# A change to a kernel

A Trainium2 kernel in raw Bass for eight cores. Each change is traced through the code before it is run; then its result is given, and at the end why.

## The inputs

From the reference program:

~~~python
D_MODEL = 1024
BATCH = 16
SEQ = 2048
DEPTH = 1
CTX_LEN = 256
GRID_W = 64
D_FOURIER = 512
N_FOURIER_GROUPS = 4
FOURIER_GROUP = D_FOURIER // N_FOURIER_GROUPS
D_RET = 512
N_RET_HEADS = 4
RET_HEAD_DIM = D_RET // N_RET_HEADS
D_MIX = D_FOURIER + D_RET
IN_SPLITS = (D_FOURIER, 2 * D_FOURIER, 2 * D_FOURIER + D_RET,
             2 * D_FOURIER + 2 * D_RET, 2 * D_FOURIER + 3 * D_RET)
D_IN = 2 * D_FOURIER + 4 * D_RET
RET_CHUNK = 128
ROPE_BASE = 10000.0
QK_SCALE = RET_HEAD_DIM ** -0.5
EPS = 1e-6
def setup_inputs(seed: int = 0) -> dict:
    key = jax.random.key(seed)
    ks = jax.random.split(key, 16)
    n = jax.random.normal
    base_gamma = 1.0 - 2.0 ** (-5.0 - np.arange(N_RET_HEADS, dtype=np.float32))
    base_logit = jnp.asarray(np.log(base_gamma / (1.0 - base_gamma)), jnp.float32)
    return {
        "x": n(ks[0], (BATCH, SEQ, D_MODEL), jnp.float32),
        "c": n(ks[1], (BATCH, D_MODEL), jnp.float32),
        "ctx": n(ks[2], (BATCH, CTX_LEN, D_MODEL), jnp.float32),
        "c_ctx": n(ks[3], (D_MODEL,), jnp.float32),
        "w_ada": n(ks[4], (DEPTH, D_MODEL, 3 * D_MODEL), jnp.float32) * (0.5 * D_MODEL ** -0.5),
        "b_ada": n(ks[5], (DEPTH, 3 * D_MODEL), jnp.float32) * 0.01,
        "g_pre": 1.0 + 0.02 * n(ks[6], (DEPTH, D_MODEL), jnp.float32),
        "g_post": 1.0 + 0.02 * n(ks[7], (DEPTH, D_MODEL), jnp.float32),
        "w_in": n(ks[8], (DEPTH, D_MODEL, D_IN), jnp.float32) * D_MODEL ** -0.5,
        "w_fourier": n(ks[9], (DEPTH, N_FOURIER_GROUPS, FOURIER_GROUP, FOURIER_GROUP), jnp.float32) * FOURIER_GROUP ** -0.5,
        "decay_logit": base_logit[None, None, :] + 0.05 * n(ks[10], (DEPTH, 2, N_RET_HEADS), jnp.float32),
        "ret_gn_gain": 1.0 + 0.02 * n(ks[11], (DEPTH, D_RET), jnp.float32),
        "w_out": n(ks[12], (DEPTH, D_MIX, D_MODEL), jnp.float32) * D_MIX ** -0.5,
    }
~~~

## The kernel

This version passes the check below. Parts that the changes do not touch are left out, as marked.

~~~python
import numpy as np
from contextlib import ExitStack
import concourse.bass as bass
import concourse.mybir as mybir
from concourse.bass_utils import run_bass_kernel_spmd
F32 = mybir.dt.float32
BF16 = mybir.dt.bfloat16
I32 = mybir.dt.int32
ALU = mybir.AluOpType
ACTF = mybir.ActivationFunctionType
N_CORES = 8
NB = 2
L = 2048
D = 1024
LC = 256
NT = L // 128
QK_SCALE = 128.0 ** -0.5
EPS = 1e-6
TOT = 205 * 1024
def host_consts():
    c = {}
    c["c_ident"] = np.eye(128, dtype=np.float32)
# ... lines 23 to 33 left out
    K = np.zeros((16, 4, 2, 2, 16, 4))
# ... lines 35 to 39 left out
    KE = np.zeros((16, 4, 2, 2, 16))
# ... lines 41 to 54 left out
    COS = np.concatenate([cosr, cosr, cosc, cosc], axis=1)
    SIN = np.concatenate([-sinr, sinr, -sinc, sinc], axis=1)
    c["c_cos"] = COS.reshape(NT, 128, 128).transpose(1, 0, 2).reshape(128, NT * 128).astype(np.float32)
    c["c_sin"] = SIN.reshape(NT, 128, 128).transpose(1, 0, 2).reshape(128, NT * 128).astype(np.float32)
    m = np.arange(128)
    diff = m[None, :] - m[:, None]
# ... lines 61 to 70 left out
CONST_SHAPES = {"c_ident": [128, 128], "c_R1": [128, 2048], "c_M": [128, 288], "c_CS": [128, 256],
                "c_cos": [128, 2048], "c_sin": [128, 2048], "c_pn": [128, 256], "c_idx": [128, 8]}
class Sems:
    def __init__(self, nc, stack, counted):
        self.nc, self.stack, self.counted = nc, stack, counted
        self.handle, self.total, self.value = {}, {}, {}
    def sem(self, name):
        if name not in self.handle:
            self.handle[name] = self.stack.enter_context(self.nc.semaphore("s_" + name))
            self.total[name] = 0
        return self.handle[name]
    def up(self, *event, by=1):
        h = self.sem(event[0])
        self.total[event[0]] += by
        assert event not in self.value, event
        self.value[event] = self.total[event[0]]
        return h
    def at(self, event):
        return 1 if self.counted is None else self.counted[event]
class Queue:
    def __init__(self, e, s):
        self.e, self.s, self.had = e, s, {}
    def wait_ge(self, *events):
        for event in events:
            if event is None:
                continue
            h, v = self.s.sem(event[0]), self.s.at(event)
            if self.had.get(event[0], 0) < v:
                self.had[event[0]] = v
                self.e.wait_ge(h, v)
class Banks:
    def __init__(self):
        self.freed_by = {}
    def take(self, k, *event):
        was = self.freed_by.get(k)
        self.freed_by[k] = event
        return was
class Mem:
    def __init__(self, nc, st):
        def din(name, shape):
            return nc.dram_tensor(name, shape, F32, kind="ExternalInput").ap()
# ... lines 112 to 125 left out
        self.out = nc.dram_tensor("out", [NB, L, D], F32, kind="ExternalOutput").ap()
        self.gg_scr = nc.dram_tensor("gg_scr", [NB, 128, D], F32).ap()
        R = st.enter_context(nc.sbuf_tensor("R", [128, TOT // 2], BF16))
        self.R, self.R32, self.RI = R, R.bitcast(F32), R.bitcast(I32)
        self.ps = [st.enter_context(nc.psum_tensor("ps%d" % i, [128, 512], F32)) for i in range(8)]
        self.psb = [p.bitcast(BF16) for p in self.ps]
        v16, v32 = self.v16, self.v32
        self.off = 0
        take = self.take
# ... lines 135 to 176 left out
        self.R1 = v16(o_R1, 2048).rearrange("p (r c) -> p r c", r=16)
        self.COS = v16(o_COS, 2048).rearrange("p (t d) -> p t d", t=NT)
        self.SIN = v16(o_SIN, 2048).rearrange("p (t d) -> p t d", t=NT)
        self.identf = v32(o_identf, 128)
        self.pn = v32(o_pn, 256)
# ... lines 182 to 197 left out
        self.norm = {}
        for key, base, n_xt, tile in (("x0", P0, 8, 4), ("x1", P0 + 37504, 4, 4)):
            self.norm[key] = self.norm_bufs(base, n_xt)
        self.off = P0 + 40448
        o_hTc = take(8 * 256 * 2)
        self.hTc = v16(o_hTc, 2048).rearrange("p (k n) -> p k n", k=8)
        self.ckf, self.ckb, self.cv = [[v16(P0 + 32768 + 2048 * i + 1024 * t, 512) for t in range(2)]
                                       for i in range(3)]
        self.norm["c0"] = self.norm["c1"] = self.norm_bufs(self.off, 2)
        self.WADG = v16(o_BIG + 49152, 8 * 1024).rearrange("p (k c) -> p k c", k=8)
        self.bg_rep = v32(P0 + 16384, 1024)
        self.gp_rep = v32(P0 + 20480, 1024)
        self.ggt = v32(P0 + 24576, 1024)
        self.srep = v16(P0 + 28672, 2048).rearrange("p (k b m) -> p k b m", k=8, b=2)
        self.off = P0
        self.U = [v16(take(1024), 512) for _ in range(2)]
        self.X = [v16(take(1024), 512) for _ in range(4)]
        self.Xs = v16(take(16384), 8192).rearrange("p (k c) -> p k c", k=16)
        self.Yt = [v16(take(2 * 16 * 66 * 2), 2 * 16 * 66).rearrange("p (s q j) -> p s q j", s=2, q=16)
                   for _ in range(4)]
        assert self.off <= TOT
        self.off = P0
        o_qkv0 = take(16 * 384 * 2)
        self.qkv = [v16(o_qkv0, 16 * 384).rearrange("p (t c) -> p t c", t=16),
                    v16(o_WINF, 16 * 384).rearrange("p (t c) -> p t c", t=16)]
        o_t1 = take(4096)
        o_t2 = take(4096)
        self.t1 = v16(o_t1, 2048).rearrange("p (t a d) -> p t a d", t=8, a=2)
        self.t2 = v16(o_t2, 2048).rearrange("p (t a d) -> p t a d", t=8, a=2)
        self.KF = v16(o_t1, 2048).rearrange("p (c d) -> p c d", c=16)
        self.KB = v16(o_t2, 2048).rearrange("p (c d) -> p c d", c=16)
        self.PT = v16(o_t2, 2048).rearrange("p (c n) -> p c n", c=16)
        self.Sf = v16(take(4096), 2048).rearrange("p (c e) -> p c e", c=16)
        self.Sb = v16(take(4096), 2048).rearrange("p (c e) -> p c e", c=16)
        self.sg = [v16(take(4096), 2048), v16(o_WINF + 12288, 2048)]
        self.st = [v32(take(512), 128) for _ in range(4)]
        self.q3 = v16(take(16 * 384 * 2), 16 * 384).rearrange("p (c n) -> p c n", c=16)
        self.kT = v16(take(4096), 2048).rearrange("p (c n) -> p c n", c=16)
        self.bn = v32(take(16 * 6 * 4), 96).rearrange("p (c s) -> p c s", c=16)
        self.rvar, self.rtA, self.rtB, self.rrs = [self.small(16) for _ in range(4)]
        self.O = v16(take(4096), 2048).rearrange("p (c e) -> p c e", c=16)
        self.mean, self.nb = self.small(16), self.small(16)
        assert self.off <= TOT
        self.off = P0
        self.GG = v32(take(4096), 1024)
        self.y = [v32(take(4096), 1024) for _ in range(8)]
        self.oss = [v32(take(32), 8) for _ in range(2)]
        self.ovar, self.otA, self.otB = [self.small(4) for _ in range(3)]
        self.ors = [self.small(4) for _ in range(2)]
        assert self.off <= P0 + 37504
    def take(self, nbytes):
        o = self.off
        self.off += (nbytes + 63) // 64 * 64
        return o
    def v16(self, o, n):
        return self.R[:, o // 2: o // 2 + n]
    def v32(self, o, n):
        return self.R32[:, o // 4: o // 4 + n]
    def vi(self, o, n):
        return self.RI[:, o // 4: o // 4 + n]
    def small(self, n):
        o = self.take(4 * n)
        return self.v32(o, n), self.vi(o, n)
    def norm_bufs(self, base, n_xt):
        self.off = base
        b = {"xt": [self.v32(self.take(4096), 1024) for _ in range(n_xt)]}
        b["xn"] = [self.v16(self.take(2048), 1024) for _ in range(2)]
        b["junk"] = [self.v16(self.take(2048), 1024) for _ in range(2)] if n_xt == 8 else b["xn"]
        b["ssq"] = [self.v32(self.take(16), 4) for _ in range(2)]
        b["var"], b["tA"], b["tB"] = [self.small(4) for _ in range(3)]
        b["rs"] = [self.v32(self.take(16), 4) for _ in range(2)]
        assert self.off <= TOT
        return b
    def W(self, ic, c0, c1):
        if c1 <= 1024:
            return self.WINF[:, ic, c0:c1]
        return self.WINR[:, ic, c0 - 1024:c1 - 1024]
def n_groups(key):
    return (4, 4) if key[0] == "x" else (1, 2)
def hT_bank(key, g):
    return 0 if key[0] == "c" else 4 * (g % 2)
def sp_program(q, s, M):
    dma = q.e.dma_start
    def norm_loads(key, src):
        n_g, nt = n_groups(key)
        bufs = M.norm[key]
        ring = len(bufs["xt"]) // nt
        for g in range(n_g):
            for t in range(nt):
                slot = nt * (g % ring) + t
                if g >= ring:
                    q.wait_ge(("xn%d" % (t % 2), key, g - ring, t))
                elif key == "x1":
                    q.wait_ge(("OT", 0, 3, 3))
                elif key[0] == "c":
                    q.wait_ge(("xT", "x0", 3, 3))
                    if key == "c1":
                        q.wait_ge(("xn%d" % (t % 2), "c0", g, t))
                dma(out=bufs["xt"][slot], in_=src[(g * nt + t) * 128:(g * nt + t + 1) * 128, :]).then_inc(
                    s.up("x%d" % slot, key, g, t, by=16), 16)
    for out, in_ in ((M.identf, M.cd["c_ident"]), (M.pn, M.cd["c_pn"]), (M.idx, M.cd["c_idx"]),
                     (M.dl, M.dl_d.partition_broadcast(128)), (M.cT, M.cT_d), (M.bT, M.bT_d),
                     (M.gpre, M.gpre_d), (M.gn, M.gn_d)):
        dma(out=out, in_=in_).then_inc(s.up("small", s.total.get("small", 0), by=16), 16)
    def shuffles(b):
        for r in range(16):
            q.wait_ge(("X", b, r))
            dma(out=M.Xs[8 * r:8 * r + 8, :, :], in_=M.X[r % 4]).then_inc(s.up("shuf%d" % (r % 4), b, r, by=16), 16)
    norm_loads("x0", M.x[0])
    norm_loads("c0", M.ctx[0])
    shuffles(0)
    norm_loads("c1", M.ctx[1])
    q.wait_ge(("G", 0, 3, 3))
    dma(out=M.bg_rep, in_=M.bgate_d.partition_broadcast(128)).then_inc(s.up("gvec", 0, by=16), 16)
    dma(out=M.gp_rep, in_=M.gpost_d.partition_broadcast(128)).then_inc(s.up("gvec", 1, by=16), 16)
    for b in range(NB):
        q.wait_ge(("gg", b, 1))
        dma(out=M.gg_scr[b], in_=M.ggt).then_inc(s.up("ggw", b, by=16), 16)
    for b in range(NB):
        dma(out=M.out[b], in_=M.x[b]).then_inc(s.up("xcopy%d" % b, b, by=16), 16)
        q.wait_ge(("ggw", b), ("l1q", b, 3, 15), ("rot", b, 3, 1), ("st", b, 3, 14))
        dma(out=M.GG, in_=M.gg_scr[b]).then_inc(s.up("ggr", b, by=16), 16)
        if b == 0:
            norm_loads("x1", M.x[1])
            shuffles(1)
    for b in range(NB):
        for t in range(NT):
            q.wait_ge(("oy%d" % (t % 8), b, t))
    q.wait_ge(("ggw", 1))
def pool_program(q, s, M):
    e, dma = q.e, q.e.dma_start
    for out, in_ in ((M.ident, M.cd["c_ident"]), (M.Mbf, M.cd["c_M"]), (M.CSbf, M.cd["c_CS"]),
                     (M.COS, M.cd["c_cos"].rearrange("p (t d) -> p t d", t=NT)),
                     (M.SIN, M.cd["c_sin"].rearrange("p (t d) -> p t d", t=NT)),
                     (M.wfbf, M.wf_d.rearrange("g c d -> c g d"))):
        dma(out=out, in_=in_).then_inc(s.up("const", s.total.get("const", 0), by=16), 16)
    wada_v = M.wada_d.rearrange("(k p) c -> p k c", p=128)
    win_v = M.win_d.rearrange("(k p) c -> p k c", p=128)
    for k in range(8):
        dma(out=M.WADA[:, k, :], in_=wada_v[:, k, 0:2048]).then_inc(s.up("wada", k, by=16), 16)
    def load_WINF(b):
        dma(out=M.WINF, in_=win_v[:, :, 0:1024]).then_inc(s.up("winf", b, by=16), 16)
    load_WINF(0)
    dma(out=M.R1, in_=M.cd["c_R1"].rearrange("p (r c) -> p r c", r=16)).then_inc(s.up("r1", by=16), 16)
    q.wait_ge(("x7", "x0", 3, 3))
    pieces = []
    for h in range(4):
        for i in range(3):
            pieces.append((1024 + 512 * i + h * 128, 128, h * 384 + 128 * i))
    pieces.append((2560, 512, 1536))
    for i, (src, n, to) in enumerate(pieces):
        dma(out=M.WINR[:, :, to:to + n], in_=win_v[:, :, src:src + n]).then_inc(s.up("winr", i, by=16), 16)
    for k in range(8):
        dma(out=M.WADG[:, k, :], in_=wada_v[:, k, 2048:3072]).then_inc(s.up("wadg", k, by=16), 16)
    for b in range(NB):
        for h in range(4):
            if h == 3:
                q.wait_ge(("rgate", b, 3, 3))
                dma(out=M.WOUT, in_=M.wout_d.rearrange("(k p) c -> p k c", p=128)).then_inc(s.up("wout", b, by=16), 16)
            def norm_even(h):
                q.wait_ge(("nb", b, h), ("O", b, h, 15))
                for c in range(0, 16, 2):
                    ins = e.tensor_scalar(out=M.O[:, c, :], in0=M.O[:, c, :], scalar1=M.rrs[0][:, c:c + 1],
                                          scalar2=M.nb[0][:, c:c + 1], op0=ALU.mult, op1=ALU.add)
                    ins.then_inc(s.up("On0", b, h, c), 1)
            for c in range(15):
                q.wait_ge(("st", b, h, c))
                if c == 0 and (b, h) != (0, 0):
                    q.wait_ge(("out", b, h - 1, 15) if h else ("out", b - 1, 3, 15))
                if c == 0 and h == 0 and b == 1:
                    q.wait_ge(("G", 1, 3, 3))
                e.tensor_copy(out=M.Sf[:, c + 1, :], in_=M.st[1 - c % 2])
                e.tensor_copy(out=M.Sb[:, 14 - c, :], in_=M.st[3 - c % 2]).then_inc(s.up("Sbf", b, h, c), 1)
                if h and c == 0:
                    norm_even(h - 1)
        norm_even(3)
        if b + 1 < NB:
            q.wait_ge(("OT", b, 3, 3), ("out", b, 3, 15), ("l1", b, 3, 15), ("rot", b, 3, 1))
            load_WINF(b + 1)
        q.wait_ge(("xcopy%d" % b, b))
        for t in range(NT):
            q.wait_ge(("yn", b, t))
            dma(out=M.out[b, t * 128:(t + 1) * 128, :], in_=M.y[t % 8], accum_op=ALU.add).then_inc(
                s.up("oy%d" % (t % 8), b, t, by=16), 16)
def pe_program(q, s, M):
    e, bank = q.e, Banks()
    ps, psb, W = M.ps, M.psb, M.W
    def norm(key, hook=None):
        n_g, nt = n_groups(key)
        for g in range(n_g):
            bo = hT_bank(key, g)
            for k in range(4):
                q.wait_ge(bank.take(bo + k, "hT%d" % (k % 2), key, g, 2 * k + 1))
            if key == "x0" and g == 0:
                q.wait_ge(("const", 80))
            for t in range(nt):
                q.wait_ge(("xn%d" % (t % 2), key, g, t))
                xn = M.norm[key]["xn"][t % 2]
                for ic in range(8):
                    ins = e.transpose(out=psb[bo + ic // 2][:, (ic % 2) * 512 + t * 128:(ic % 2) * 512 + (t + 1) * 128],
                                      in_=xn[:, ic * 128:(ic + 1) * 128], identity=M.ident)
                ins.then_inc(s.up("xT", key, g, t), 1)
            if hook and g == 0:
                hook()
    def ada():
        q.wait_ge(("siluT",), ("wada", 7))
        q.wait_ge(bank.take(4, "ada"))
        for jc in range(16):
            for ic in range(8):
                ins = e.matmul(ps[4][:, jc * 3:jc * 3 + 3], M.WADA[:, ic, jc * 128:(jc + 1) * 128],
                               M.siluT[:, ic * 3:ic * 3 + 3], start=ic == 0, stop=ic == 7)
        ins.then_inc(s.up("adaP"), 1)
    def fourier(b):
        q.wait_ge(("winf", b), ("r1",), ("hT0", "x%d" % b, 3, 5), ("hT1", "x%d" % b, 3, 7))
        def fproj(r):
            q.wait_ge(bank.take(r % 2, "U", b, r))
            for ic in range(8):
                ins = e.matmul(ps[r % 2][:, :], M.hT[:, ic, r:2048:16], W(ic, 0, 512), start=ic == 0, stop=ic == 7)
            ins.then_inc(s.up("fproj", b, r), 1)
        def st1(r):
            q.wait_ge(("U", b, r))
            q.wait_ge(bank.take(2 + r % 2, "X", b, r))
            e.matmul(ps[2 + r % 2][:, :], M.R1[:, r, :], M.U[r % 2], start=True, stop=True).then_inc(
                s.up("st1", b, r), 1)
        def fgate(k):
            g, tg, pg = k // 4, k % 4, 4 + k % 2
            q.wait_ge(bank.take(pg, "sf", b, k))
            for ic in range(8):
                ins = e.matmul(ps[pg][:, :], W(ic, 512 + g * 128, 512 + (g + 1) * 128),
                               M.hT[:, ic, tg * 512:(tg + 1) * 512], start=ic == 0, stop=ic == 7)
            ins.then_inc(s.up("fgate", b, k), 1)
        def E():
            q.wait_ge(bank.take(0, "YE", b))
            for g in range(4):
                ins = e.matmul(ps[0][:, g * 32:(g + 1) * 32], M.Xs[:, 0, g * 128:(g + 1) * 128], M.Mbf[:, 256:288],
                               start=True, stop=True)
            ins.then_inc(s.up("Ep", b), 1)
        def S2(g):
            for kq in range(4):
                q.wait_ge(bank.take(4 + kq, "Y", b, g, kq))
                for kk in range(4):
                    c0 = 0 if kq or kk else 128
                    ins = e.matmul(ps[4 + kq][:, kk * 128:(kk + 1) * 128],
                                   M.Xs[:, kq * 4 + kk, g * 128:(g + 1) * 128], M.Mbf[:, c0:c0 + 128],
                                   start=True, stop=True)
                ins.then_inc(s.up("S2", b, g, kq), 1)
        def G(g):
            q.wait_ge(("Y", b, g, 3), ("YE", b))
            for lp in range(4):
                q.wait_ge(bank.take(lp, "G", b, g, lp))
                q0, mir = 8 * (lp % 2), lp // 2
                e.matmul(ps[lp][:, :], M.ABm[:, g, 0, :], M.Yt[g][:, 0, q0:q0 + 8, mir:mir + 64],
                         start=True, stop=False)
                e.matmul(ps[lp][:, :], M.ABm[:, g, 1 + mir, :], M.Yt[g][:, 1, q0:q0 + 8, mir:mir + 64],
                         start=False, stop=True).then_inc(s.up("Gp", b, g, lp), 1)
# ... lines 453 to 494 left out
    def gate():
        q.wait_ge(("wadg", 7), ("srep", 1))
        for b in range(NB):
            for half in range(2):
                bk = 1 + b * 2 + half
                q.wait_ge(bank.take(bk, "gg", b, half))
                for ic in range(8):
                    ins = e.matmul(ps[bk][:, :], M.srep[:, ic, b, :], M.WADG[:, ic, half * 512:half * 512 + 512],
                                   start=ic == 0, stop=ic == 7)
                ins.then_inc(s.up("ggp", b, half), 1)
# ... lines 505 to 539 left out
    def l2(b, h):
        qkv = M.qkv[h % 2]
        q.wait_ge(("S0c", b, h))
        for cg in range(5):
# ... lines 544 to 552 left out
            if cg >= 1:
                for cc in range(4):
                    c = (cg - 1) * 4 + cc
                    k = 4 + c % 4
                    q.wait_ge(("PT", b, h, cg - 1), ("Sbf", b, h, 14))
                    q.wait_ge(bank.take(k, "O", b, h, c))
                    e.matmul(ps[k][:, 0:128], M.PT[:, c, :], qkv[:, c, 256:384], start=True, stop=False)
# ... lines 560 to 563 left out
    def tail(b, h):
        yield
        for cg in range(4):
            k = cg % 2
            q.wait_ge(("On0", b, h, cg * 4 + 2), ("On1", b, h, cg * 4 + 3))
            q.wait_ge(bank.take(k, "OT", b, h, cg))
            for cc in range(4):
                ins = e.transpose(out=psb[k][:, cc * 128:(cc + 1) * 128], in_=M.O[:, cg * 4 + cc, :], identity=M.ident)
            ins.then_inc(s.up("OTp", b, h, cg), 1)
            yield
    def out(b):
        q.wait_ge(("wout", b), ("OT", b, 3, 3))
        for t in range(NT):
            for half in range(2):
                k = (t % 4) * 2 + half
                q.wait_ge(bank.take(k, "osq", b, t, half))
                for kc in range(8):
                    ins = e.matmul(ps[k][:, :], M.mixT[:, kc, t * 128:(t + 1) * 128],
                                   M.WOUT[:, kc, half * 512:(half + 1) * 512], start=kc == 0, stop=kc == 7)
                ins.then_inc(s.up("oP", b, t, half), 1)
# ... lines 584 to 605 left out
    def adv(g, n):
        for _ in range(n):
            next(g, None)
    for _ in proj(0):
# ... lines 610 to 612 left out
        for _ in rot(h):
            adv(nxt, 4)
        end = tail(h - 1) if h >= 1 else iter(())
        for k, _ in enumerate(l1(h)):
            if k in (0, 12, 13, 14, 15):
                next(end, None)
        for _ in end:
            pass
        for _ in l2(h):
            adv(nxt, 1)
        for _ in nxt:
            pass
    for _ in tail(3):
        pass
def act_program(q, s, M):
    e = q.e
    ps, psb = M.ps, M.psb
    def act(out, in_, func, **kw):
        return e.activation(out=out, in_=in_, func=func, **kw)
    def norm(key, hook=None):
        n_g, nt = n_groups(key)
        bufs, row = M.norm[key], (int(key[1]) if key[0] == "x" else 2)
        ring = len(bufs["xt"]) // nt
        dst = M.hT if key[0] == "x" else M.hTc
        def squares(g):
            if ring == 1 and g:
                q.wait_ge(("xT", key, g - 1, nt - 1))
            elif key == "c1":
                q.wait_ge(("xT", "c0", 0, 1))
            for t in range(nt):
                slot = nt * (g % ring) + t
                q.wait_ge(("x%d" % slot, key, g, t))
                if g * nt + t >= 2:
                    q.wait_ge(("ssq", key, g * nt + t - 2))
                act(bufs["junk"][t % 2], bufs["xt"][slot], ACTF.Square,
                    accum_out=bufs["ssq"][g % 2][:, t:t + 1]).then_inc(s.up("ssq", key, g * nt + t), 1)
        def scale(g):
            q.wait_ge(("rs", key, g))
            for t in range(0, nt, 2):
                before = (g, t - 2) if t else (g - 1, nt - 2) if g else None
                if before:
                    q.wait_ge(("xT", key, *before))
                act(bufs["xn"][0], bufs["xt"][nt * (g % ring) + t], ACTF.Copy,
                    scale=bufs["rs"][g % 2][:, t:t + 1]).then_inc(s.up("xn0", key, g, t), 1)
        def evict(g):
            bo = hT_bank(key, g)
            q.wait_ge(("xT", key, g, nt - 1), ("aff",))
            for ic in (0, 1, 4, 5):
                src = psb[bo + ic // 2][:, (ic % 2) * 512:(ic % 2) * 512 + nt * 128]
                act(dst[:, ic, g * nt * 128:(g + 1) * nt * 128], src, ACTF.Identity, scale=M.aT[:, ic, row:row + 1],
                    bias=M.shT[:, ic, row:row + 1]).then_inc(s.up("hT0", key, g, ic), 1)
        if ring == 2:
            squares(0)
            for g in range(n_g):
                scale(g)
                if g + 1 < n_g:
                    squares(g + 1)
                if g == 0 and hook:
                    hook()
                evict(g)
        else:
            for g in range(n_g):
                squares(g)
                scale(g)
                evict(g)
    def ada():
        act(M.siluT, M.cT, ACTF.Silu).then_inc(s.up("siluT"), 1)
    def fourier(b):
        def sf(k):
            q.wait_ge(("fgate", b, k))
            act(M.mixT[:, k // 4, k % 4 * 512:(k % 4 + 1) * 512], ps[4 + k % 2][:, :],
                ACTF.Silu).then_inc(s.up("sf", b, k), 1)
        if b:
            for t in range(8, 16):
                q.wait_ge(("oy%d" % (t % 8), b - 1, t))
        for r in range(16):
            q.wait_ge(("st1", b, r))
            if r >= 4:
                q.wait_ge(("shuf%d" % (r % 4), b, r - 4))
            act(M.X[r % 4], ps[2 + r % 2][:, :], ACTF.Copy).then_inc(s.up("X", b, r), 1)
            if r >= 4:
                sf(r - 4)
        for k in range(12, 16):
            sf(k)
        q.wait_ge(("Ep", b))
        for g in range(4):
            act(M.Yt[g][:, :, :, 64], ps[0][:, g * 32:(g + 1) * 32].rearrange("p (s q) -> p s q", s=2),
                ACTF.Copy).then_inc(s.up("YE", b) if g == 3 else s.up("YE_", b, g), 1)
        for g in range(4):
            for kq in range(4):
                q.wait_ge(("S2", b, g, kq))
                act(M.Yt[g].rearrange("p s q j -> p (s q) j")[:, :, kq * 16:(kq + 1) * 16].rearrange(
                        "p a (k j) -> p a k j", k=4),
                    ps[4 + kq].rearrange("p (k a j) -> p a k j", k=4, a=32), ACTF.Copy).then_inc(
                        s.up("Y", b, g, kq), 1)
    def context(b):
        norm("c%d" % b)
        for t in range(2):
            q.wait_ge(("ckv", b, t))
            if b:
                q.wait_ge(("S0p", 0, 1))
            q.wait_ge(("G", 0, 3, 3))
            act(M.cv[t], ps[5 + 2 * t][:, :], ACTF.Copy).then_inc(s.up("cv", b, t), 1)
        for sd in range(2):
            q.wait_ge(("S0p", b, sd))
            act(M.S0[b][:, sd, :, :], ps[sd].rearrange("p (h e) -> p h e", h=4), ACTF.Copy).then_inc(
                s.up("S0", b, sd), 1)
    def proj(b, h):
        if h >= 2:
            q.wait_ge(("out", b, h - 2, 15), ("l1", b, h - 2, 15))
        elif h == 0 and b == 0:
            q.wait_ge(("ggp", 1, 1), ("ggw", 1), ("gg", 1, 1))
        for t in range(16):
            k = t % 4 if t < 12 else t % 2
            q.wait_ge(("proj", b, h, t))
            act(M.qkv[h % 2][:, t, :], ps[k][:, 0:384], ACTF.Copy).then_inc(s.up("qkv", b, h, t), 1)
            yield
        for tg in range(4):
            q.wait_ge(("rgate", b, h, tg))
            if h >= 2:
                q.wait_ge(("OT", b, h - 2, 3))
            act(M.sg[h % 2][:, tg * 512:(tg + 1) * 512], ps[tg % 2][:, :], ACTF.Silu).then_inc(
                s.up("sg", b, h, tg), 1)
            yield
    def rot(b, h):
        yield
        yield
        q.wait_ge(("S0", b, 1))
        if (b, h) != (0, 0):
            q.wait_ge(("out", b, h - 1, 15) if h else ("G", 1, 3, 3))
        act(M.Sf[:, 0, :], M.S0[b][:, 0, h, :], ACTF.Copy)
        act(M.Sb[:, 15, :], M.S0[b][:, 1, h, :], ACTF.Copy).then_inc(s.up("S0c", b, h), 1)
        yield
    def l1(b, h):
        for c in range(16):
            k = 2 + c % 3
            q.wait_ge(("l1", b, h, c))
            if c == 0 and h:
                q.wait_ge(("out", b, h - 1, 15))
            act(M.q3[:, c, :], ps[k][:, 0:384], ACTF.Copy).then_inc(s.up("l1q", b, h, c), 1)
            act(M.kT[:, c, :], psb[k][:, 768:896], ACTF.Copy).then_inc(s.up("l1k", b, h, c), 1)
            yield
    def l2(b, h):
        for cg in range(5):
            if cg < 4:
                yield
            if cg >= 1:
                for cc in range(4):
                    c = (cg - 1) * 4 + cc
                    q.wait_ge(("bn", b, h, c))
                    if h and c == 0:
                        q.wait_ge(("OTp", b, h - 1, 3))
                    act(M.O[:, c, :], ps[4 + c % 4][:, 0:128], ACTF.Copy).then_inc(s.up("O", b, h, c), 1)
                    yield
    def tail(b, h):
        q.wait_ge(("nb", b, h), ("O", b, h, 15))
        for c in range(1, 16, 2):
            act(M.O[:, c, :], M.O[:, c, :], ACTF.Identity, scale=M.rrs[0][:, c:c + 1],
                bias=M.nb[0][:, c:c + 1]).then_inc(s.up("On1", b, h, c), 1)
        yield
        for cg in range(4):
            yield
    def out(b):
        for t in range(NT):
            y = M.y[t % 8]
            if t == 0:
                q.wait_ge(("OT", b, 3, 3), ("On0", b, 3, 14), ("ggr", b))
            if t >= 8:
                q.wait_ge(("oy%d" % (t % 8), b, t - 8))
            if t >= 8 and t % 4 == 0:
                q.wait_ge(("ors", b, t // 4 - 2))
            for half in range(2):
                k = (t % 4) * 2 + half
                q.wait_ge(("oP", b, t, half))
                act(y[:, half * 512:(half + 1) * 512], ps[k][:, :], ACTF.Copy).then_inc(s.up("oc", b, t, half), 1)
                q.wait_ge(("oc", b, t, half))
                act(ps[k][:, :], ps[k][:, :], ACTF.Square,
                    accum_out=M.oss[t // 4 % 2][:, t % 4 * 2 + half:t % 4 * 2 + half + 1]).then_inc(
                        s.up("osq", b, t, half), 1)
    q.wait_ge(("small", 112))
    act(M.e1, M.dl, ACTF.Exp, scale=-1.0).then_inc(s.up("e1"), 1)
    q.wait_ge(("e1",))
    act(M.spl, M.e1, ACTF.Ln, bias=1.0).then_inc(s.up("spl"), 1)
    q.wait_ge(("lg",))
    act(M.gC, M.lg, ACTF.Exp, scale=128.0)
    for i, (lo, ic) in enumerate([(0, 0), (4, 1), (0, 2), (4, 3), (0, 4), (4, 5)]):
        ins = act(M.kq[:, 4 * i:4 * i + 4], M.lg[:, lo:lo + 4], ACTF.Exp, scale=M.idx[:, ic:ic + 1])
    ins.then_inc(s.up("kq"), 1)
    for h in range(4):
        q.wait_ge(("tmpD", h))
        act(M.DT[:, h, :], M.tmpD[h], ACTF.Exp).then_inc(s.up("DT", h), 1)
    q.wait_ge(("ABp",))
    for g in range(4):
        c0 = (g % 2) * 256
        act(M.ABm[:, g, 0:2, :], ps[5 + g // 2][:, c0:c0 + 256].rearrange("p (s d) -> p s d", s=2),
            ACTF.Copy)
        act(M.ABm[:, g, 2, :], ps[5 + g // 2][:, c0 + 128:c0 + 256], ACTF.Copy, scale=-1.0).then_inc(s.up("AB", g), 1)
    norm("x0", hook=ada)
    for b in range(NB):
        fourier(b)
        if b == 0:
            for bb in range(NB):
                context(bb)
        retention_order(lambda h: proj(b, h), lambda h: rot(b, h), lambda h: l1(b, h), lambda h: l2(b, h),
                        lambda h: tail(b, h))
        out(b)
        if b + 1 < NB:
            norm("x%d" % (b + 1))
def dve_program(q, s, M):
    e = q.e
    ps, psb = M.ps, M.psb
    step = [0]
    def tt(out, in0, in1, op):
        return e.tensor_tensor(out=out, in0=in0, in1=in1, op=op)
    def ts(out, in0, s1, s2, op0, op1=None):
        if op1 is None:
            return e.tensor_scalar(out=out, in0=in0, scalar1=s1, scalar2=None, op0=op0)
        return e.tensor_scalar(out=out, in0=in0, scalar1=s1, scalar2=s2, op0=op0, op1=op1)
    def stt(out, in0, sc, in1, op0, op1):
        return e.scalar_tensor_tensor(out=out, in0=in0, scalar=sc, in1=in1, op0=op0, op1=op1)
    def chain(ins):
        step[0] += 1
        ins.then_inc(s.up("chain", step[0]), 1)
        q.wait_ge(("chain", step[0]))
    def rsqrt(var, out, tA, tB):
        v, vi = var
        a, ai = tA
        b = tB[0]
        chain(e.tensor_scalar(out=ai, in0=vi, scalar1=1, scalar2=None, op0=ALU.arith_shift_right))
        chain(e.tensor_scalar(out=ai, in0=ai, scalar1=-1, scalar2=1597463007, op0=ALU.mult, op1=ALU.add))
        for it in range(3):
            chain(tt(b, a, a, ALU.mult))
            chain(tt(b, b, v, ALU.mult))
            chain(ts(b, b, -0.5, 1.5, ALU.mult, ALU.add))
            if it < 2:
                chain(tt(a, a, b, ALU.mult))
        return tt(out, a, b, ALU.mult)
    def cut(t, n):
        return t[0][:, 0:n], t[1][:, 0:n]
    def norm(key, hook=None):
        n_g, nt = n_groups(key)
        bufs, row = M.norm[key], (int(key[1]) if key[0] == "x" else 2)
        ring = len(bufs["xt"]) // nt
        dst = M.hT if key[0] == "x" else M.hTc
        var, tA, tB = [cut(bufs[n], nt) for n in ("var", "tA", "tB")]
        def rstd(g):
            q.wait_ge(("ssq", key, g * nt + nt - 1))
            chain(ts(var[0], bufs["ssq"][g % 2][:, 0:nt], 1.0 / D, EPS, ALU.mult, ALU.add))
            rsqrt(var, bufs["rs"][g % 2][:, 0:nt], tA, tB).then_inc(s.up("rs", key, g), 1)
        def scale(g):
            q.wait_ge(("rs", key, g))
            for t in range(1, nt, 2):
                before = (g, t - 2) if t > 1 else (g - 1, nt - 1) if g else None
                if before:
                    q.wait_ge(("xT", key, *before))
                ts(bufs["xn"][1], bufs["xt"][nt * (g % ring) + t], bufs["rs"][g % 2][:, t:t + 1], None,
                   ALU.mult).then_inc(s.up("xn1", key, g, t), 1)
        def evict(g):
            bo = hT_bank(key, g)
            q.wait_ge(("xT", key, g, nt - 1), ("aff",))
            for ic in (2, 3, 6, 7):
                src = psb[bo + ic // 2][:, (ic % 2) * 512:(ic % 2) * 512 + nt * 128]
                ts(dst[:, ic, g * nt * 128:(g + 1) * nt * 128], src, M.aT[:, ic, row:row + 1],
                   M.shT[:, ic, row:row + 1], ALU.mult, ALU.add).then_inc(s.up("hT1", key, g, ic), 1)
        if ring == 2:
            rstd(0)
            for g in range(n_g):
                scale(g)
                if g + 1 < n_g:
                    rstd(g + 1)
                if g == 0 and hook:
                    hook()
                evict(g)
        else:
            for g in range(n_g):
                rstd(g)
                scale(g)
                evict(g)
    def ada():
        q.wait_ge(("adaP",))
        chain(e.tensor_copy(out=M.adaT, in_=ps[4][:, 0:48]))
        ada3 = M.adaT.rearrange("p (j r) -> p j r", j=16)
        tt(M.shT, ada3[:, 0:8, :], M.bT[:, 0:8].unsqueeze(2).to_broadcast([128, 8, 3]), ALU.add).then_inc(
            s.up("ada"), 1)
        chain(tt(M.aT, ada3[:, 8:16, :], M.bT[:, 8:16].unsqueeze(2).to_broadcast([128, 8, 3]), ALU.add))
        stt(M.aT, M.aT, 1.0, M.gpre.unsqueeze(2).to_broadcast([128, 8, 3]), ALU.add, ALU.mult).then_inc(
            s.up("aff"), 1)
    def fourier(b):
# ... lines 901 to 905 left out
        for g in range(4):
            toks = M.mixT[:, g, :].rearrange("p (q j) -> p q j", q=16)
            for lp in range(4):
# ... lines 909 to 912 left out
                else:
                    o = toks[:, 8 * (3 - lp):8 * (3 - lp) + 8, 64:128]
                    z = ps[lp].rearrange("p (q j) -> p q j", q=8)[:, ::-1, ::-1]
                tt(o, z, o, ALU.mult).then_inc(s.up("G", b, g, lp), 1)
    def context(b):
        norm("c%d" % b)
        for t in range(2):
            q.wait_ge(("ckv", b, t))
            if b:
                q.wait_ge(("S0p", 0, 1))
            kp = ps[4 + 2 * t].rearrange("p (h d) -> p h d", h=4)
            tf, tb = [M.kq[:, c0:c0 + 4].unsqueeze(2).to_broadcast([128, 4, 128])
                      for c0 in ((16, 4) if t == 0 else (0, 20))]
            tt(M.ckf[t].rearrange("p (h d) -> p h d", h=4), kp, tf, ALU.mult)
            tt(M.ckb[t].rearrange("p (h d) -> p h d", h=4), kp, tb, ALU.mult).then_inc(s.up("ckb", b, t), 1)
    def gate():
        sil3 = M.siluT.rearrange("p (k r) -> p k r", k=8)
# ... lines 930 to 933 left out
        for b in range(NB):
            for half in range(2):
# ... lines 936 to 938 left out
                c0 = half * 512
                chain(tt(M.ggt[:, c0:c0 + 512], ps[1 + b * 2 + half][:, :], M.bg_rep[:, c0:c0 + 512], ALU.add))
                tt(M.ggt[:, c0:c0 + 512], M.ggt[:, c0:c0 + 512], M.gp_rep[:, c0:c0 + 512], ALU.mult).then_inc(
                    s.up("gg", b, half), 1)
    def rot(b, h):
# ... lines 944 to 946 left out
        for hf in range(2):
            q.wait_ge(("qkv", b, h, 8 * hf + 7))
            sl = slice(8 * hf, 8 * hf + 8)
            X = qkv[:, sl, 0:256].rearrange("p t (a d) -> p t a d", a=2)
            if hf:
                q.wait_ge(("rot", b, h, 0))
            for a in range(2):
                tt(M.t1[:, :, a, :], X[:, :, a, :], M.COS[:, sl, :], ALU.mult)
                Xa = X[:, :, a, :].rearrange("p t (f u j) -> p t f u j", f=2, u=2)
                t2a = M.t2[:, :, a, :].rearrange("p t (f u j) -> p t f u j", f=2, u=2)
                Sa = M.SIN[:, sl, :].rearrange("p t (f u j) -> p t f u j", f=2, u=2)
                tt(t2a[:, :, :, 0, :], Xa[:, :, :, 1, :], Sa[:, :, :, 0, :], ALU.mult)
                ins = tt(t2a[:, :, :, 1, :], Xa[:, :, :, 0, :], Sa[:, :, :, 1, :], ALU.mult)
            chain(ins)
            for a in range(2):
                ins = tt(X[:, :, a, :], M.t1[:, :, a, :], M.t2[:, :, a, :], ALU.add)
            ins.then_inc(s.up("rot", b, h, hf), 1)
            yield
# ... lines 965 to 969 left out
        if h:
            q.wait_ge(("Sbf", b, h - 1, 14))
        e.tensor_copy(out=M.st[0], in_=M.S0[b][:, 0, h, :])
        e.tensor_copy(out=M.st[2], in_=M.S0[b][:, 1, h, :]).then_inc(s.up("st0", b, h), 1)
        yield
    def l1(b, h):
        for c in range(16):
            if c < 15:
                cur, nxt = c % 2, 1 - c % 2
                q.wait_ge(("st", b, h, c - 1) if c else ("st0", b, h))
                q.wait_ge(("KV", b, h, c))
                if c >= 2:
                    q.wait_ge(("Sbf", b, h, c - 2))
                pa = ps[5 + c % 3]
                stt(M.st[nxt], M.st[cur], M.gC[:, h:h + 1], pa[:, 0:128], ALU.mult, ALU.add)
                stt(M.st[2 + nxt], M.st[2 + cur], M.gC[:, 4 + h:5 + h], pa[:, 128:256], ALU.mult, ALU.add).then_inc(
                    s.up("st", b, h, c), 1)
            yield
    def l2(b, h):
        for cg in range(5):
            if cg < 4:
                q.wait_ge(("score", b, h, cg))
                if cg == 0:
                    q.wait_ge(("KV", b, h, 14))
                tt(M.PT[:, cg * 4:(cg + 1) * 4, :], ps[2 + cg % 2].rearrange("p (c n) -> p c n", c=4),
                   M.DT[:, h:h + 1, :].to_broadcast([128, 4, 128]), ALU.mult).then_inc(s.up("PT", b, h, cg), 1)
                yield
            if cg >= 1:
                for cc in range(4):
                    c = (cg - 1) * 4 + cc
                    q.wait_ge(("out", b, h, c))
                    e.bn_stats(out=M.bn[:, c, :], in_=ps[4 + c % 4][:, 0:128]).then_inc(s.up("bn", b, h, c), 1)
                    yield
    def tail(b, h):
        m, tA, tB, var, rs, nb = M.mean[0], M.rtA[0], M.rtB[0], M.rvar[0], M.rrs[0], M.nb[0]
        bn = M.bn
        q.wait_ge(("bn", b, h, 15))
        if h:
            q.wait_ge(("On0", b, h - 1, 14), ("On1", b, h - 1, 15))
        tt(m, bn[:, :, 1], bn[:, :, 4], ALU.add)
        chain(tt(tA, bn[:, :, 1], bn[:, :, 4], ALU.subtract))
        tt(tA, tA, tA, ALU.mult)
        chain(tt(tB, bn[:, :, 2], bn[:, :, 5], ALU.add))
        chain(ts(tB, tB, 1.0 / 128, EPS, ALU.mult, ALU.add))
        chain(stt(var, tA, 0.25, tB, ALU.mult, ALU.add))
        ts(m, m, 0.5, None, ALU.mult)
        chain(rsqrt(M.rvar, rs, M.rtA, M.rtB))
        stt(nb, m, -1.0, rs, ALU.mult, ALU.mult).then_inc(s.up("nb", b, h), 1)
        yield
        for cg in range(4):
            q.wait_ge(("OTp", b, h, cg), ("sg", b, h, cg))
            stt(M.mixT[:, 4 + h, cg * 512:(cg + 1) * 512], psb[cg % 2][:, 0:512], M.gn[:, h:h + 1],
                M.sg[h % 2][:, cg * 512:(cg + 1) * 512], ALU.mult, ALU.mult).then_inc(s.up("OT", b, h, cg), 1)
            yield
    def out(b):
        q.wait_ge(("ggr", b))
        for g in range(4):
            ss2 = M.oss[g % 2].rearrange("p (t h) -> p t h", h=2)
            q.wait_ge(("osq", b, g * 4 + 3, 1))
            chain(tt(M.ovar[0], ss2[:, :, 0], ss2[:, :, 1], ALU.add))
            chain(ts(M.ovar[0], M.ovar[0], 1.0 / D, EPS, ALU.mult, ALU.add))
            rsqrt(M.ovar, M.ors[g % 2][0], M.otA, M.otB).then_inc(s.up("ors", b, g), 1)
            q.wait_ge(("ors", b, g))
            for t in range(4):
                y = M.y[(g * 4 + t) % 8]
                stt(y, y, M.ors[g % 2][0][:, t:t + 1], M.GG, ALU.mult, ALU.mult).then_inc(
                    s.up("yn", b, g * 4 + t), 1)
    q.wait_ge(("spl",))
    ts(M.lg, M.spl, -1.0, None, ALU.mult).then_inc(s.up("lg"), 1)
    q.wait_ge(("lg",))
    for h in range(4):
        chain(ts(M.tmpD[h], M.pn[:, 0:128], M.lg[:, h:h + 1], None, ALU.mult))
        stt(M.tmpD[h], M.pn[:, 128:256], M.lg[:, 4 + h:5 + h], M.tmpD[h], ALU.mult, ALU.add).then_inc(
            s.up("tmpD", h), 1)
    q.wait_ge(("kq",))
    for h in range(4):
        ts(M.QM[:, h, 0:128], M.identf, QK_SCALE, None, ALU.mult)
        ts(M.QM[:, h, 128:256], M.identf, M.kq[:, 8 + h:9 + h], QK_SCALE, ALU.mult, ALU.mult)
        ts(M.QM[:, h, 256:384], M.identf, M.kq[:, 12 + h:13 + h], QK_SCALE, ALU.mult, ALU.mult).then_inc(
            s.up("QM", h), 1)
    norm("x0", hook=ada)
    for b in range(NB):
        fourier(b)
        if b == 0:
            for bb in range(NB):
                context(bb)
            gate()
        retention_order(lambda h: iter([None] * 20), lambda h: rot(b, h), lambda h: l1(b, h), lambda h: l2(b, h),
                        lambda h: tail(b, h))
        out(b)
        if b + 1 < NB:
            norm("x%d" % (b + 1))
def emit(counted):
    nc = bass.Bass("TRN2", target_bir_lowering=False)
    st = ExitStack()
    M = Mem(nc, st)
    s = Sems(nc, st, counted)
    with nc.Block() as block:
        @block.tensor
        def _(eng):
            pe_program(Queue(eng, s), s, M)
        @block.scalar
        def _(eng):
            act_program(Queue(eng, s), s, M)
        @block.vector
        def _(eng):
            dve_program(Queue(eng, s), s, M)
        @block.gpsimd
        def _(eng):
            pool_program(Queue(eng, s), s, M)
        @block.sync
        def _(eng):
            sp_program(Queue(eng, s), s, M)
    st.close()
    return nc, s.value
def build_program():
    return emit(emit(None)[1])[0]
_CACHE = {}
# ... lines 1088 to 1117 left out
~~~

## The check

Each version is built for the chip and then run in the instruction-level simulator with its race detector on. The run must end, and the outputs must be finite and agree with the reference within bounds. A version can fail by a data race, a semaphore race, a deadlock, NaN or inf, wrong values, a read of memory that it has not written, or a refusal by the build. The simulator fills memory that was never written with NaN and refuses most reads of bytes that still belong to an earlier tile.

## Change 1, to the kernel above

~~~diff
--- before.py
+++ after.py
@@ -240,7 +240,8 @@
         assert self.off <= TOT
         self.off = P0
         self.GG = v32(take(4096), 1024)
-        self.y = [v32(take(4096), 1024) for _ in range(8)]
+        self.y = [v32(take(4096), 1024) for _ in range(4)]
+        self.xr = [v32(take(4096), 1024) for _ in range(4)]
         self.oss = [v32(take(32), 8) for _ in range(2)]
         self.ovar, self.otA, self.otB = [self.small(4) for _ in range(3)]
         self.ors = [self.small(4) for _ in range(2)]
@@ -278,11 +279,11 @@
     return 0 if key[0] == "c" else 4 * (g % 2)
 def sp_program(q, s, M):
     dma = q.e.dma_start
-    def norm_loads(key, src):
+    def norm_loads(key, src, g0=0, g1=None):
         n_g, nt = n_groups(key)
         bufs = M.norm[key]
         ring = len(bufs["xt"]) // nt
-        for g in range(n_g):
+        for g in range(g0, g1 or n_g):
             for t in range(nt):
                 slot = nt * (g % ring) + t
                 if g >= ring:
@@ -314,15 +315,24 @@
         q.wait_ge(("gg", b, 1))
         dma(out=M.gg_scr[b], in_=M.ggt).then_inc(s.up("ggw", b, by=16), 16)
     for b in range(NB):
-        dma(out=M.out[b], in_=M.x[b]).then_inc(s.up("xcopy%d" % b, b, by=16), 16)
         q.wait_ge(("ggw", b), ("l1q", b, 3, 15), ("rot", b, 3, 1), ("st", b, 3, 14))
         dma(out=M.GG, in_=M.gg_scr[b]).then_inc(s.up("ggr", b, by=16), 16)
         if b == 0:
-            norm_loads("x1", M.x[1])
+            norm_loads("x1", M.x[1], 0, 1)
+        for t in range(4):
+            dma(out=M.xr[t], in_=M.x[b, t * 128:(t + 1) * 128, :]).then_inc(s.up("xr%d" % t, b, t, by=16), 16)
+        for t in range(NT):
+            q.wait_ge(("yn", b, t))
+            dma(out=M.out[b, t * 128:(t + 1) * 128, :], in_=M.y[t % 4]).then_inc(s.up("oy%d" % (t % 4), b, t, by=16), 16)
+            if t + 4 < NT:
+                dma(out=M.xr[t % 4], in_=M.x[b, (t + 4) * 128:(t + 5) * 128, :]).then_inc(
+                    s.up("xr%d" % (t % 4), b, t + 4, by=16), 16)
+        if b == 0:
+            norm_loads("x1", M.x[1], 1)
             shuffles(1)
     for b in range(NB):
         for t in range(NT):
-            q.wait_ge(("oy%d" % (t % 8), b, t))
+            q.wait_ge(("oy%d" % (t % 4), b, t))
     q.wait_ge(("ggw", 1))
 def pool_program(q, s, M):
     e, dma = q.e, q.e.dma_start
@@ -374,11 +384,6 @@
         if b + 1 < NB:
             q.wait_ge(("OT", b, 3, 3), ("out", b, 3, 15), ("l1", b, 3, 15), ("rot", b, 3, 1))
             load_WINF(b + 1)
-        q.wait_ge(("xcopy%d" % b, b))
-        for t in range(NT):
-            q.wait_ge(("yn", b, t))
-            dma(out=M.out[b, t * 128:(t + 1) * 128, :], in_=M.y[t % 8], accum_op=ALU.add).then_inc(
-                s.up("oy%d" % (t % 8), b, t, by=16), 16)
 def pe_program(q, s, M):
     e, bank = q.e, Banks()
     ps, psb, W = M.ps, M.psb, M.W
@@ -683,8 +688,8 @@
             act(M.mixT[:, k // 4, k % 4 * 512:(k % 4 + 1) * 512], ps[4 + k % 2][:, :],
                 ACTF.Silu).then_inc(s.up("sf", b, k), 1)
         if b:
-            for t in range(8, 16):
-                q.wait_ge(("oy%d" % (t % 8), b - 1, t))
+            for t in range(12, 16):
+                q.wait_ge(("oy%d" % (t % 4), b - 1, t))
         for r in range(16):
             q.wait_ge(("st1", b, r))
             if r >= 4:
@@ -774,11 +779,11 @@
             yield
     def out(b):
         for t in range(NT):
-            y = M.y[t % 8]
+            y = M.y[t % 4]
             if t == 0:
                 q.wait_ge(("OT", b, 3, 3), ("On0", b, 3, 14), ("ggr", b))
-            if t >= 8:
-                q.wait_ge(("oy%d" % (t % 8), b, t - 8))
+            if t >= 4:
+                q.wait_ge(("oy%d" % (t % 4), b, t - 4))
             if t >= 8 and t % 4 == 0:
                 q.wait_ge(("ors", b, t // 4 - 2))
             for half in range(2):
@@ -1021,6 +1026,9 @@
             stt(M.mixT[:, 4 + h, cg * 512:(cg + 1) * 512], psb[cg % 2][:, 0:512], M.gn[:, h:h + 1],
                 M.sg[h % 2][:, cg * 512:(cg + 1) * 512], ALU.mult, ALU.mult).then_inc(s.up("OT", b, h, cg), 1)
             yield
+    def plus_x(b, t):
+        q.wait_ge(("yg", b, t), ("xr%d" % (t % 4), b, t))
+        tt(M.y[t % 4], M.y[t % 4], M.xr[t % 4], ALU.add).then_inc(s.up("yn", b, t), 1)
     def out(b):
         q.wait_ge(("ggr", b))
         for g in range(4):
@@ -1031,9 +1039,11 @@
             rsqrt(M.ovar, M.ors[g % 2][0], M.otA, M.otB).then_inc(s.up("ors", b, g), 1)
             q.wait_ge(("ors", b, g))
             for t in range(4):
-                y = M.y[(g * 4 + t) % 8]
-                stt(y, y, M.ors[g % 2][0][:, t:t + 1], M.GG, ALU.mult, ALU.mult).then_inc(
-                    s.up("yn", b, g * 4 + t), 1)
+                y = M.y[t]
+                stt(y, y, M.ors[g % 2][0][:, t:t + 1], M.GG, ALU.mult, ALU.mult).then_inc(s.up("yg", b, g * 4 + t), 1)
+                if t:
+                    plus_x(b, g * 4 + t - 1)
+            plus_x(b, g * 4 + 3)
     q.wait_ge(("spl",))
     ts(M.lg, M.spl, -1.0, None, ALU.mult).then_inc(s.up("lg"), 1)
     q.wait_ge(("lg",))
~~~

### Trace

1. Hunks, in order.
- Mem: `y` drops to four tiles and `xr` takes the other four. Both lie in the P0 region.
- `norm_loads` gains `g0, g1`.
- SP: the DRAM-to-DRAM `xcopy` goes. SP now loads `xr[0..3]`, then per t waits `yn`, stores `y[t % 4]` to `out`, and reloads `xr`. The x1 loads are split into group 0 before and groups 1..3 after. The final waits use `oy%d` mod 4.
- Pool: the `xcopy` wait and the accumulating stores go, with their `yn` waits.
- ACT `fourier(1)`: waits `oy` for t 12..15 instead of 8..15.
- ACT `out`: y mod 4, and `oy(t-4)` awaited from t=4.
- DVE: `stt` now increments `yg`; the new `plus_x` waits `yg` and `xr`, adds, and increments `yn`.

2. Space. GG is 4096, y 4×4096 and xr 4×4096, so 36864 bytes, the same as GG plus eight y tiles. The small buffers after it are unchanged, so `assert self.off <= P0 + 37504` holds as it did. Offsets from P0: GG 0..4096, y 4096..20480, xr[0] 20480..24576, xr[1] 24576..28672, xr[2] 28672..32768, xr[3] 32768..36864.

3. What else lies there? The retention layout from P0: qkv0 12288 bytes (0..12288), t1 to 16384, t2 (also PT) to 20480, Sf 20480..24576, Sb 24576..28672, sg[0] 28672..32768, the four `st` tiles 32768..34816, q3 34816..47104. So xr[0] is exactly Sf, xr[1] is exactly Sb, xr[2] is sg[0], and xr[3] is all of `st` plus the first 2048 bytes of q3. The old y[4..7] had these addresses, but were written by ACT after `q.wait_ge(("OT", b, 3, 3), ("On0", b, 3, 14), ("ggr", b))`. The new writer is a DMA on SP, so SP's own waits must be checked.

4. `norm_loads` with (0, 1) runs g=0; with `g0=1, g1=None`, `g1 or n_g` gives 4 and runs 1..3. x1 has ring 1, so g≥1 waits `("xn%d", "x1", g-1, t)` and reuses slot t. For g=0 each load waits `("OT", 0, 3, 3)`. The event names and their order per semaphore are unchanged.

5. SP with b=0. It waits `ggw 0`, `l1q(0,3,15)`, `rot(0,3,1)`, `st(0,3,14)`, loads GG, and enters `norm_loads("x1", M.x[1], 0, 1)`, which waits OT(0,3,3) before issuing. The xr loads follow on the same queue. Does OT(0,3,3) cover every user of 20480..36864? It follows OTp, which follows On0/On1, which follow O(0,3,15), bn and the PE `out` event. PE's O matmuls wait `("Sbf", b, h, 14)`, so Pool has finished with `st`, Sf and Sb. sg[0] served h=2, whose OT precedes on DVE. The first batch is ordered by that wait, although it is written for another buffer.

6. SP with b=1. The branch `if b == 0` is skipped, so there is no OT wait. The sequence is `q.wait_ge(("ggw", b), ("l1q", b, 3, 15), ("rot", b, 3, 1), ("st", b, 3, 14))`, the GG load, then at once `dma(out=M.xr[t], in_=M.x[b, ...])` for t=0..3. Do these four events order the last Sf/Sb/st accesses of batch 1? `st(1,3,14)` is incremented by DVE's `stt` into st[1] and st[3] (c=14, nxt=1). Pool then waits that same event, `q.wait_ge(("st", b, h, c))`, and does `e.tensor_copy(out=M.Sf[:, c + 1, :], in_=M.st[1 - c % 2])`: at c=14 it reads st[1] and writes Sf[:,15]. The next line reads st[3] and writes Sb[:,0]. Sbf(1,3,14) reports these done, and SP waits neither it nor any event that follows from it before these loads.
So the xr[0] DMA writes Sf bytes beside Pool's write of Sf[:,15], and the xr[3] DMA writes st beside Pool's read. Both merely follow the same increment.

7. Could an earlier SP wait carry the order? Before the b=1 pass SP waited `yn(0, t)`, `xn(x1, ...)` and `X(1, r)` in `shuffles(1)`. All belong to steps before batch 1's retention, so none implies Sbf(1,3,14). The GG load does not help: its completion is not awaited by SP, and the Trainium skill's DMA page says placing DMAs on one queue does not order them; it would say nothing about Pool anyway.
PE is exposed too: the O matmuls of `l2` for h=3 run after Sbf(1,3,14). Their lines on Sf, Sb and q3 are left out, but Pool's printed accesses suffice. This is a race on every schedule, since no path orders the pair.

8. Would something stop the run earlier? Deadlock in batch 0: ACT at t=4 waits oy(0), which SP stores after yn(0), which DVE makes after osq(3,1) and xr(0). ACT supplies osq(3,1) before t=4, and SP issues xr(0) after OT. PE banks k=(t%4)*2+half free by osq(t-4). For g=1, osq(7,1) needs oy(0..3), stored by SP in order. At t=8 ACT waits ors(0), already done. No cycle appears. x1 groups 1..3 are loaded after yn(0,15), and ACT's norm x1 runs after `out(0)`, so nothing earlier needs them.

9. Semaphores. Semaphore oy0 carries t=0,4,8,12; the store for t=4 is issued after yn(4), which follows ACT's wait on oy(0), so one DMA is in flight per semaphore. xr0's t=4 load is issued after yn(0), whose `plus_x` awaited xr(0). The reload therefore also follows the DVE read of xr[0]. `yg` is awaited by DVE before the in-place add, which is needed because the vector page says a same-engine read after write is not safe unaided.

10. Batch boundary. `fourier(1)` writes X, Xs and Yt over y and xr; ACT waits oy for 12..15, which implies yn(0,15) and all xr reads, and SP's shuffles wait X(1,r). Pool no longer waits yn(0,t), but its next Sf write waits st(1,0,0), which DVE makes after `out(0)`. These places close. The `plus_x` operands are fp32 SBUF tiles, which VectorE takes; `out` is now written by plain stores only.

11. Weighing. The one fault is in batch 1: the first four xr loads overwrite Sf, Sb and st while Pool (and PE's l2) may still use them. The batch 0 path is saved only by the wait inside `norm_loads`. With the race detector on, this unordered pair should be reported before any damaged values reach an output. Wrong values would be the second consequence. The forecast is a data race.

Verdict before the run: it fails with a data race (chance of passing: 4 in 100).

### Result

The version failed with a data race.

~~~text
RaceCondition: Single-core race (core 0)
WRITE(R) without proper synchronization with prior op WRITE(R) which is Pool instruction #337, but this WRITE is only synchronized with Pool instructions through #336. The current op is SDMA packets on HWDGE queue of SP (qSPDynamicHW) engines 0,1,2,3,4,5,6,7,8,9,10,11,12,13,14,15 (#114 on engine 0).
Prior Instruction I-10309 :  PL TensorCopy out=[dt.bfloat16@R_set+85792:[[104960, 128], [1, 128]]] in=[dt.float32@R_set+45072:[[52480, 128], [1, 128]]] 
Current Instruction I-10523 :  SP DMACopy out=[dt.float32@R_set+42000:[[52480, 128], [1, 1024]]] in=[dt.float32@x_set+2097152:[[1024, 128], [1, 1024]]] queue=qSPDynamicHW mode=Copy oob_is_err=True cce_op=AluOpType.bypass single_packet=False ant_dge_precooked=True  update:S[s_xr0]+=16
~~~

## Trying a fix

Step 6 found this fault. The DMA is `M.xr[0]` at b=1 (`x_set+2097152`), over Sf's bytes. `st(1,3,14)` follows only Sbf(1,3,12), hence "through #336"; #337 is the c=13 copy of st[0] into Sf[:,14]. SP must wait OT(1,3,3), which covers Pool, PE and DVE users of all four tiles.

~~~diff
--- before.py
+++ after.py
@@ -320,4 +320,5 @@
         if b == 0:
             norm_loads("x1", M.x[1], 0, 1)
+        q.wait_ge(("OT", b, 3, 3))
         for t in range(4):
             dma(out=M.xr[t], in_=M.x[b, t * 128:(t + 1) * 128, :]).then_inc(s.up("xr%d" % t, b, t, by=16), 16)
~~~

OT(b,3,3) comes after OTp, the On0/On1 normalisation and the O matmuls, which wait Sbf(b,3,14), so the Sf, Sb, st, sg and q3 accesses under `xr` precede the loads. In batch 0 SP already had that count. No cycle arises: OT needs neither `xr` nor any later SP transfer, and GG is issued before the wait. Space and counts stay as they were. Later reloads and the x1 split seem ordered; left-out lines keep some doubt. Chance of passing: 91 in 100.

The patched version passed the check.

The run confirms that the added wait removes the race and that no deadlock follows; the patched version was not run on a chip. It cures the fault. It gives up the overlap of batch 1's first `xr` loads with the end of head 3. "SP must wait OT(1,3,3)" is too strong: by the printed lines Pool's copies need just Sbf(1,3,14) and `sg[0]` OT(1,2,3), with a PE event for Sf, Sb and q3. No other printed place needs mending.

## Why change 1 failed

The rule is from the code: a loader must wait for the last user of the bytes that its tile overlays, in every batch. Before the change, ACT wrote these bytes as `y[4..7]`, after `("OT", b, 3, 3)` in both batches. The move to SP kept that order just where `norm_loads` happened to supply it.

A chip could be harmed too (not run): nothing orders the DMA with Pool's write of `Sf`, so either can overwrite the other.

The trace in hindsight. The forecast was right. Step 6 decided it, and it holds: batch 1 skips the OT wait, and `st` at c=14 does not cover Pool's later copies.

Step 6 names the c=14 pair, which is unordered too, but does not use the `c - 2` wait, which sets how far Pool is covered.

Step 3 sees that `xr[2]` is `sg[0]`, but no step traces it in batch 1. By the printed part of the emission order, the last two OT reads of `sg[0]` for h=2 follow `st` at c=14 on DVE, so that load was unordered too (not run alone). The patched version's OT wait covers it.

PE's reads of `Sf` and `Sb` rested on left-out lines, as step 7 says. The patched version's pass supports steps 8 to 10 in the simulator.

To carry over. When a write into overlaid SBUF moves to another queue, check that the waits of that queue order it, directly or through other events, after every earlier read and write of the old bytes in every batch, not only in the batch where another load's wait happens to stand before it.
